# A change to a kernel

A Trainium2 kernel in raw Bass. Each change is traced through the code before it is run; then its result is given, and at the end why.

## The inputs

From the reference program:

~~~python
D_MODEL = 1024
BATCH = 1
SEQ = 512
DEPTH = 2
N_MIXERS = 2
N_HGRN_LAYERS = (DEPTH + 1) // 2
N_ATTN_LAYERS = DEPTH // 2
HGRN_EXPAND = 128
HGRN_HEADS = D_MODEL // HGRN_EXPAND
HGRN_KEY_DIM = HGRN_EXPAND
HGRN_VAL_DIM = D_MODEL // HGRN_HEADS
HGRN_QK_WIDTH = HGRN_HEADS * HGRN_KEY_DIM
HGRN_V_WIDTH = HGRN_HEADS * HGRN_VAL_DIM
HGRN_IN_WIDTH = 2 * HGRN_QK_WIDTH + 2 * HGRN_V_WIDTH
HGRN_CHUNK = 64
ATTN_HEAD_DIM = 128
DILATED_GROUPS = ((128, 1), (512, 4), (2048, 16))
HEADS_PER_GROUP = 4
N_GROUPS = len(DILATED_GROUPS)
ATTN_HEADS = HEADS_PER_GROUP * N_GROUPS
ATTN_WIDTH = ATTN_HEADS * ATTN_HEAD_DIM
ROPE_THETA = 10000.0
D_FF = ((8 * D_MODEL // 3 + 255) // 256) * 256
NORM_EPS = 1e-6
DEPTH_2 = 1
D_RNN = D_MODEL
RG_HEADS = 4
RG_BLOCK = D_RNN // RG_HEADS
RG_C = 8.0
CONV4_WIDTH = 4
D_CONV = D_MODEL
CONV3_WIDTH = 3
D_FF_2 = ((8 * D_MODEL + 3 * 256 - 1) // (3 * 256)) * 256
PLE_DIM = 256
EPS = 1e-6
W_IN = sum(IN_SPLITS)
_drawn_inputs = setup_inputs
def setup_inputs(seed=0):
    out = dict(first_inputs(seed))
    for name, value in second_inputs(seed + 1).items():
        if name != "x":
            out[name + "_2"] = value
    return out
def setup_inputs(seed=0):
    import zlib
    import numpy as np
    out = dict(_drawn_inputs(seed))
    spreads = {}
    factors = {'hgrn_out_norm': 3.08,
     'b_rg_r_2': 61.482,
     'b_rg_i_2': 32.893,
     'g_ple_2': 7.301,
     'norm_ffn': 3.586,
     'attn_w_qkv': 3.229,
     'attn_w_out': 3.226}
    for name, (base, spread) in spreads.items():
        noise = np.random.default_rng([zlib.crc32(name.encode()), seed]).standard_normal(out[name].shape)
        drawn = base * np.exp(spread * noise) if base else spread * noise
        out[name] = __import__('jax').numpy.asarray(drawn.astype(out[name].dtype))
    for name, factor in factors.items():
        out[name] = (out[name] * factor).astype(out[name].dtype)
    return out
~~~

## The kernel

This version passes the check below. Parts that the changes do not touch are left out, as marked.

~~~python
from contextlib import ExitStack
import itertools
import numpy as np
import concourse.bass as bass
from concourse import mybir
F32 = mybir.dt.float32
F32R = mybir.dt.float32r
U8 = mybir.dt.uint8
ALU = mybir.AluOpType
ACT = mybir.ActivationFunctionType
AX_X = mybir.AxisListType.X
P = 128
HP = P // 2
S = 512
DM = 1024
KC = DM // P
DFF = 2816
FT = DFF // P
TT = S // P
HG = 8
AH = 12
GH = 4
PLE = 256
PANEL = 2048
HALF = PANEL // KC
LEAST_BLOCK = 16
CUT = 32
LEVELS = (64, 32, 16, 8, 4, 2, 1)
EPS = 1e-6
ATT_SCALE = 128 ** -0.5
MASKED = -1e30
RG_C = 8.0
V_NORM = 0
V_LB = V_NORM + 9 * KC
V_HG = V_LB + 3 * KC
V_C4W = V_HG + 1
V_C4B = V_C4W + 4 * KC
V_BR = V_C4B + KC
V_BI = V_BR + KC
V_LAM = V_BI + KC
V_C3W = V_LAM + KC
V_ALL = V_C3W + 3 * KC
def panel_plan():
    at, first = 0, {}
    for name, n in (("f", 4), ("q", 4), ("i", 4), ("g", 4), ("hgrn_out", 4),
                    ("up0", FT), ("down0", 12),
                    ("a0", 6), ("a1", 4), ("a2", 4), ("v1", 2), ("v2", 2), ("attn_out", 8),
                    ("up1", FT), ("down1", 12),
                    ("rx", 4), ("cx", 8), ("rg", 2), ("bg", 8), ("yg", 8), ("rg_out", 4),
                    ("up2", FT), ("down2", 12), ("ple", 1), ("gate", 4)):
        first[name] = at
        at += n
    first["end"] = at
    return first
def group_plan():
    at, first = 0, {}
    for name, n in (("f", 4), ("q", 4), ("i", 4), ("g", 4), ("hgrn_out", 4),
                    ("up0", FT), ("down0", 4),
                    ("a0", 6), ("a1", 4), ("a2", 4), ("v1", 2), ("v2", 2), ("attn_out", 4),
                    ("up1", FT), ("down1", 4),
                    ("rx", 4), ("cx", 8), ("rg", 8), ("bg", 8), ("yg", 8), ("rg_out", 4),
                    ("up2", FT), ("down2", 4), ("ple", 4), ("gate", 4)):
        first[name] = at
        at += n
    return first
SQ0 = [KC * m for m in range(5)] + [KC * (m + 1) for m in range(5, 8)]
GAIN = [V_NORM + KC * m for m in range(5)] + [V_NORM + KC * (m + 1) for m in range(5, 8)]
TWIN = 4
HALVED = 4
WARM = 10
def splits_before(m):
    return m - 1 + (m > TWIN)
PAN = panel_plan()
GRP = group_plan()
PAIRS = HG // 2
STEPS = len(LEVELS) + 1
def mixer_order():
    f, q, i, g = PAN["f"], PAN["q"], PAN["i"], PAN["g"]
    order = [f, q, i, i + 1, i + 2, i + 3]
    for k in range(1, PAIRS):
        order += [f + k, q + k, g + k - 1]
    return order + [g + PAIRS - 1]
MIX = mixer_order()
HOUT = len(MIX)
LATE_HEADS = 5
TWO_LEVELS = 2
LEVEL_SLICES = ((0, 4, 3, 3, 3, 3, 3, 5), (0, 3, 3, 3, 3, 4, 3, 5), (0, 4, 3, 3, 3, 3, 2, 3), (0, 3, 2, 3, 2, 2, 2, 1))
HEAD_STEPS = {1: ((0, 0),), 2: ((0, 1),), 3: ((0, 2),), 4: ((0, 3), (1, 0)), 5: ((1, 1),), 6: ((1, 2),), 7: ((1, 3),)}
SLICES_BEFORE = [0] + list(itertools.accumulate(n for row in LEVEL_SLICES for n in row))
def at_f(p):
    return 6 + 3 * (p - 1) if p else 0
def at_q(p):
    return at_f(p) + 1
def at_g(p):
    return 8 + 3 * p if p < PAIRS - 1 else HOUT - 1
class Chain:
    def __init__(self, eng, sem):
        self.eng, self.sem, self.base, self.k, self.i, self.per = eng, sem, 0, 0, None, 0
    def now(self):
        return self.base + self.k if self.i is None else self.per * self.i + (self.base + self.k)
    def step(self, ins):
        ins.then_inc(self.sem, 1)
        self.k += 1
    def settle(self):
        self.eng.wait_ge(self.sem, self.now())
    def link(self, ins):
        self.step(ins)
        self.settle()
    def enter(self, i, per):
        self.base += self.k
        self.k, self.i, self.per = 0, i, per
    def leave(self, n):
        assert self.k == self.per, f"{self.k} steps in the body, {self.per} stated"
        self.base += self.per * n
        self.k, self.i = 0, None
FIRST_CUTS = (0, 1, 2, 4, 6, KC)
FIRST_PIECES = list(zip(FIRST_CUTS, FIRST_CUTS[1:]))
FAC_LO = 32
ROWS = 2 * CUT + GH
def row_of(hd):
    return CUT * (hd // GH) + hd % GH
def build(nc, wall, x_t, p_t, vecs_d, ident_d, cs_d, lmask_d, amask_d, sel_d, out_t):
    with ExitStack() as ctx:
        UNIT = 4 * S
        def sb(name, shape, dt=F32):
            return ctx.enter_context(nc.sbuf_tensor(name, shape, dt))
        def sem(name):
            return ctx.enter_context(nc.semaphore(name))
        h = sb("h", [P, KC, S])
        raw = sb("raw", [P, 2, PANEL])
        w_hi = sb("w_hi", [P, 2, PANEL], F32R)
        w_lo = sb("w_lo", [P, 2, PANEL], F32R)
        sq = sb("sq", [P, 2, S])
        region = {"un": (nc.sbuf_base + 31) // 32 * 32, "sq": (nc.sbuf_base + 31) // 32 * 32 - 2 * UNIT}
        un = sb("un", [P, 2, S])
        ssq = sb("ssq", [P, S])
        region["ssq2"] = (nc.sbuf_base + 31) // 32 * 32
        ssq2 = sb("ssq2", [P, S])
        rstd2 = sb("rstd2", [P, S])
        rstd = sb("rstd", [P, S])
        rcol = sb("rcol", [P, 2 * TT])
        ones_r = sb("ones_r", [P, P], F32R)
        ones = ones_r[:].bitcast(F32)
        ident = sb("ident", [P, P])
        vecs = sb("vecs", [P, V_ALL])
        eps = sb("eps", [P, 1])
        lb = sb("lb", [P, 6, KC])
        spl = sb("spl", [P, 6, KC])
        lmask = sb("lmask", [P, len(LEVELS) + 1, P], U8)
        amask = sb("amask", [P, 4, P])
        region["sel"] = (nc.sbuf_base + 31) // 32 * 32
        sel = sb("sel", [P, GH, P])
        cols = sb("cols", [P, 8, TT])
        k_endt, state = (t[:, 0:3 * P].rearrange("p (c d) -> p c d", d=P) for t in (ssq, ssq2))
        mst, lst = (t[:, 0:ROWS * TT].rearrange("p (g n) -> p g n", n=TT) for t in (ssq2, rstd2))
        sb("pad", [P, 16 + 2 * AH * TT])
        region["u"] = (nc.sbuf_base + 31) // 32 * 32
        sb("region_u", [P, 2 * KC * S])
        region["a"] = (nc.sbuf_base + 31) // 32 * 32
        sb("region_a", [P, 2 * FT * S])
        def place(name, where, unit, shape, dt=F32):
            return nc.alloc_sbuf_tensor_at(name, shape, dt, offset=region[where] + int(unit * UNIT))
        u_hi = place("u_hi", "u", 0, [P, KC, S], F32R)
        u_lo = place("u_lo", "u", KC, [P, KC, S], F32R)
        act_hi = place("act_hi", "a", 0, [P, FT, S], F32R)
        act_lo = place("act_lo", "a", FT, [P, FT, S], F32R)
        o_hi = place("o_hi", "a", 0, [P, HG, S], F32R)
        forget = place("forget", "a", 6, [P, 2 * S])
        o_lo = place("o_lo", "a", 8, [P, HG, S], F32R)
        query = place("query", "a", 14, [P, 2 * S])
        q_dec = [place(f"q_dec{e}", "a", 16 + 2 * e, [P, 2 * S]) for e in range(2)]
        key = [place(f"key{e}", "a", 20 + 2 * e, [P, 2 * S]) for e in range(2)]
        decay = [place(f"decay{e}", "a", 24 + 2 * e, [P, 2 * S]) for e in range(2)]
        val = place("val", "a", 28, [P, TT, DM])
        gate = place("gate", "a", 36, [P, 4, S])
        scores_of_pair = [place(f"score_pair{e}", "a", 40 + 2 * e, [P, 2 * S]) for e in range(2)]
        key_next = place("key_next", "a", 4, [P, 2 * S])
        q_next = place("q_next", "a", 12, [P, 2 * S])
        scores = [scores_of_pair[n // 2][:, (n % 2) * S:(n % 2 + 1) * S] for n in range(4)]
        lmask_f = place("lmask_f", "a", 41, [P, len(LEVELS) + 1, P])
        first_raw = [place(f"first_raw{p}", "a", 16 + 20 * p, [P, PANEL]) for p in range(2)]
        first_whi = [place(f"first_whi{p}", "a", 28 - 28 * p, [P, PANEL], F32R) for p in range(2)]
        first_wlo = [place(f"first_wlo{p}", "a", 32 - 24 * p, [P, PANEL], F32R) for p in range(2)]
        first_sq = place("first_sq", "a", 20, [P, KC, S])
        aqk = place("aqk", "a", 0, [P, 2 * AH, S])
        av = place("av", "a", 24, [P, 3, TT, S])
        o_raw = place("o_raw", "a", 0, [P, AH, S])
        ao_hi = place("ao_hi", "a", 12, [P, AH, S], F32R)
        ao_lo = place("ao_lo", "a", 24, [P, AH, S], F32R)
        cs = place("cs", "a", 36, [P, 2, S])
        rot = place("rot", "a", 38, [P, 2, S])
        s_ab = [place("s_a", "a", 40, [P, TT, P]), place("s_b", "a", 41, [P, TT, P])]
        av_moved = [place(f"av_moved{n}", *(("un", n - 2) if n // 2 else ("a", 42 + n)), [P, S]) for n in range(TT)]
        pt_a = place("pt_a", "a", 42, [P, TT, P])
        pt_b = place("pt_b", "a", 43, [P, TT, P])
        sel_r = place("sel_r", "sel", 0, [P, GH, P], F32R)
        erow = place("erow", "a", 12, [GH, 3, S])
        fac = place("fac", "a", 36, [P, 3, S], F32R)
        trow = place("trow", "a", 39, [GH, S])
        x4 = place("x4", "a", 0, [P, KC, S])
        x4_hi = place("x4_hi", "a", 8, [P, KC, S], F32R)
        x4_lo = place("x4_lo", "a", 16, [P, KC, S], F32R)
        rr = place("rr", "a", 24, [P, KC, S])
        cc = place("cc", "a", 32, [P, KC, S])
        m2 = place("m2", "a", 8, [P, KC, S])
        m_hi = place("m_hi", "a", 8, [P, KC, S], F32R)
        m_lo = place("m_lo", "a", 16, [P, KC, S], F32R)
        asq = place("asq", "a", 40, [P, 2, S])
        gel = place("gel", "a", 42, [P, 2, S])
        side = place("side", "a", 0, [P, KC, S])
        late_gate = place("late_gate", "a", 8, [P, S // 2])[:]
        sq8 = place("sq8", "a", 16, [P, KC, S])
        sum_hi = [place(f"sum_hi{a}", where, 0, [P, S], F32R) for a, where in enumerate(("sq", "un"))]
        sum_lo = [place(f"sum_lo{a}", where, 1, [P, S], F32R) for a, where in enumerate(("sq", "un"))]
        kept_hi = place("kept_hi", "a", 24, [P, 2, P], F32R)
        kept_lo = place("kept_lo", "a", 25, [P, 2, P], F32R)
        p_hi = place("p_hi", "ssq2", 0, [P, 2, S], F32R)
        p_lo = place("p_lo", "un", 0, [P, 2, S], F32R)
        PB = [ctx.enter_context(nc.psum_tensor(f"bank{i}", [P, S], F32)) for i in range(8)]
        MS = PB[4]
        def pair(g):
            return PB[2 * (g % 2)], PB[2 * (g % 2) + 1]
        def token_bank(n_th, t):
            return PB[6 + t] if n_th == 0 and t < 2 else PB[(2, 3, 6, 7)[t]] if n_th == 2 else PB[t]
        raw_loaded = [sem("raw_loaded0"), sem("raw_loaded1")]
        x_loaded = [sem(f"x_loaded{j}") for j in range(KC // 2)]
        vecs_loaded = sem("vecs_loaded")
        p_loaded = sem("p_loaded")
        const_loaded = sem("const_loaded")
        cs_loaded = sem("cs_loaded")
        out_stored = sem("out_stored")
        hi_ready = sem("hi_ready")
        lo_ready = sem("lo_ready")
        panel_done = sem("panel_done")
        group_free = sem("group_free")
        consts_ready = sem("consts_ready")
        waits_apart = sem("waits_apart")
        act_chain = sem("act_chain")
        dve_chain = sem("dve_chain")
        masks_ready = sem("masks_ready")
        h_ready = sem("h_ready")
        sq_ready = sem("sq_ready")
        sum_added = sem("sum_added")
        sum_turned = sem("sum_turned")
        sum_folded = sem("sum_folded")
        sum_upper = sem("sum_upper")
        sum_split = sem("sum_split")
        ms_ready = sem("ms_ready")
        columns_done = sem("columns_done")
        columns_scaled = sem("columns_scaled")
        rstd_ready = sem("rstd_ready")
        gains_joined = sem("gains_joined")
        first_loaded = [[sem(f"first_loaded{p}_{n}") for n in range(len(FIRST_PIECES))] for p in range(2)]
        x0_loaded = sem("x0_loaded")
        first_hi = sem("first_hi")
        first_lo = sem("first_lo")
        out_lo = sem("out_lo")
        osq_upper = sem("osq_upper")
        osq_split = sem("osq_split")
        o_made = sem("o_made")
        ohi_made = sem("ohi_made")
        uhi_ready = sem("uhi_ready")
        u_ready = sem("u_ready")
        sgin_ready = sem("sgin_ready")
        sg_ready = sem("sg_ready")
        r4_ready = sem("r4_ready")
        t5_ready = sem("t5_ready")
        r5_ready = sem("r5_ready")
        fin_ready = sem("fin_ready")
        qin_ready = sem("qin_ready")
        gin_ready = sem("gin_ready")
        query_ready = sem("query_ready")
        gate_ready = sem("gate_ready")
        forget_ready = sem("forget_ready")
        key_ready = sem("key_ready")
        tok_done = sem("tok_done")
        pin_ready = sem("pin_ready")
        bin_ready = sem("bin_ready")
        yin_ready = sem("yin_ready")
        act_ready = sem("act_ready")
        fsig_ready = sem("fsig_ready")
        lev_done = sem("lev_done")
        lev_free = sem("lev_free")
        first_dec = sem("first_dec")
        qdec_ready = sem("qdec_ready")
        qnext_ready = sem("qnext_ready")
# ... lines 287 to 360 left out
        def turn_of(m, a):
            return (un if m == TWIN and a == 0 else sq)[0:HP, 1, :]
        def wait_apart(eng, s, value):
            eng.wait_ge(s, value)
            eng.sem_inc(waits_apart, 1)
        def vec(first, j):
            return vecs[:, first + j:first + j + 1]
        def vec_i(first, i, step, s):
            return vecs[:, bass.ds(i * step + (first + s), 1)]
        def span_of(l):
            return 1 << (l - 1)
# ... lines 372 to 377 left out
        def halves_of(t, l):
            m = span_of(l)
            b = t.rearrange("p (n c) -> p n c", c=2 * m)
            return b[:, :, 0:m], b[:, :, m:2 * m]
        def later_half(t, l):
            m = span_of(l)
            return t.rearrange("p (a n c) -> p a n c", a=2 * TT, c=2 * m)[:, :, :, m:2 * m]
        def levels_at(p, l):
            if p >= TWO_LEVELS or l < 2 or p == 0 and l < 4:
                return (l,)
            return (l - 1, l) if l % 2 else ()
        def ahead(p, l):
            return l > 1 and l % 2 and l in levels_at(p, l) and len(levels_at(p, l)) == 2
        def next_at(p, l):
            return (STEPS // 2 - 1) * p + l // 2 - 1
        def quarters_of(t, l):
            b = t.rearrange("p (n c) -> p n c", c=4 * span_of(l))
            return [b[:, :, k * span_of(l):(k + 1) * span_of(l)] for k in range(4)]
        def level_mask(l):
            m = span_of(l)
            t = lmask[:, LEVELS.index(m), :].rearrange("p (a n c) -> p a n c", a=1, c=2 * m)[:, :, :, m:2 * m]
            return t.to_broadcast([P, 2 * TT, P // (2 * m), m])
        def beside_rows(m, b, odd):
            return slice(2 * m * b + m * odd, 2 * m * b + m * odd + m)
        def level_bank(l):
            return PB[5 + l % 2]
        def ends_of(p, l):
            t = decay_at(p, l).rearrange("p (n two) -> p n two", two=2)
            to = [P, S // span_of(l), span_of(l)]
            return t[:, :, 0:1].to_broadcast(to), t[:, :, 1:2].to_broadcast(to)
        def quarter_end(p, l, k):
            t = decay_at(p, l).rearrange("p (n four) -> p n four", four=4)
            return t[:, :, k:k + 1].to_broadcast([P, S // (2 * span_of(l)), span_of(l)])
        def late_head(p, l):
            if l == 5 and p:
                return 2 * p - 2
            if l == 1 and p > 1:
                return 2 * p - 3
        def tail_bank(hd):
            return PB[5] if hd == HG - 1 else PB[7]
        def root_bank(hd):
            return PB[6] if hd == HG - 1 else MS
        def key_bank(hd):
            return PB[hd - 1] if hd >= HG - 2 else tail_bank(hd)
        def root_of(hd):
            return rstd if hd == HG - 1 else rstd2
        def keys_turned(hd):
            t = decay[0][:, 0:3 * P].rearrange("p (c d) -> p c d", d=P)
            return t if hd == HG - 1 else k_endt
        def states_of(hd):
            t = decay[0][:, S:S + 3 * P].rearrange("p (c d) -> p c d", d=P)
            return t if hd == HG - 1 else state
        def score_bank(hd):
            return PB[5] if hd < GH else PB[5 + hd % 2]
        def turn_bank(hd):
            return PB[7] if hd < GH or hd % 2 == 0 else MS
        def weigh_bank(hd):
            return PB[7] if hd < GH else PB[(4, 5, 6, 7, 2, 3, 2, 3)[hd - GH]]
        def factor_bank(hd):
            return PB[(5, 6, 7, 4)[hd % 4]]
        def scores_of(hd):
            return s_ab[0 if hd < GH else hd % 2]
        def turned_scores(hd):
            return pt_a[:] if hd < GH else aqk[:, AH + hd, :].rearrange("p (n c) -> p n c", c=P)
        def row_bank(g):
            t = PB[5][CUT * g:CUT * g + GH, :]
            return by_residue(t, g) if g else in_order(t)
        def inverse_row():
            return PB[7][0:GH, :]
        def in_order(t, g=1):
            if g == 2:
                return t.rearrange("p (a b r) -> p a b r", b=TT, r=TT)
            return t.rearrange("p (a r) -> p a r", r=TT)
        def lrow(g):
            return ssq[0:GH, :] if g == 2 else sq[0:GH, g, :]
        def by_four(t):
            return t.rearrange("p (a r) -> p r a", r=TT)
        def by_residue(t, g=1):
            if g == 2:
                return t.rearrange("p (r b a) -> p a b r", r=TT, b=TT)
            return t.rearrange("p (r a) -> p a r", r=TT)
        def blocks_of(hd):
            at = hd // 2 % 2 * TT * CUT
            return s_ab[hd % 2][:].rearrange("p n c -> p (n c)")[:, at:at + TT * CUT]
        def by_tile(t):
            return t.rearrange("p (r a) -> p r a", r=TT)
        def qk_banks(g, t):
            return (PB[6], PB[7]) if (g, t) == (0, 2) else (PB[0], PB[1]) if (g, t) == (0, 3) else pair(GRP[f"a{g}"] + t)
        def rg_banks(q):
            return [PB[n] for n in ((4, 5), (6, 7), (0, 1), (2, 3))[q]]
        def side_weights(w):
            return w[:, PAN["ple"] % 2, :].rearrange("p (k c) -> p k c", c=DM)
        def tokens(t):
            return slice(t * S // 2, (t + 1) * S // 2)
        def part_bank(t, j):
            if t and j < 6:
                return PB[j + 1]
            return pair(GRP["gate"] + (2 if t else j // 2))[j % 2]
        def sum_bank(t):
            return PB[7] if t else MS
        def parts_before(t, j):
            return HALVED * t + j
        def ple_banks(q):
            return (PB[5], PB[6]) if q == 2 else pair(GRP["ple"] + q)
        def rx_banks(t):
            return [PB[n] for n in ((0, 1), (2, 3), (6, 7), (4, 5))[t]]
# ... lines 484 to 496 left out
            def first_weights(n):
                a, b = FIRST_PIECES[n]
                for p in range(2):
                    sp.dma_start(first_raw[p][:, a * HALF:b * HALF], wall[MIX[p]][:, a * HALF:b * HALF])\
                        .then_inc(first_loaded[p][n], 16)
# ... lines 502 to 549 left out
        def _(pool):
# ... lines 551 to 601 left out
            def head_lower(hd):
                pool.wait_ge(osq_upper, hd + 1)
                nc.gpsimd.tensor_tensor(sum_lo[1][:], sq[:, hd % 2, :], sum_hi[1][:].bitcast(F32), ALU.subtract)\
                    .then_inc(osq_split, 1)
# ... lines 606 to 620 left out
            for p in range(PAIRS):
                lo_piece(6 + 3 * p, 0, 4) if p == 0 else lo_piece(6 + 3 * p, 2, 4)
                if p < TWO_LEVELS:
                    fold_keys(p, 1)
                    lo_piece(7 + 3 * p, 0, 4)
# ... lines 626 to 677 left out
        def _(act):
            ch = Chain(act, act_chain)
            def af(out, in_, func, **k):
                return nc.scalar.activation(out, in_, func, **k)
# ... lines 682 to 701 left out
            def gain_of(m, j):
                return vec(GAIN[m] + (KC if m == TWIN else 0), j)
# ... lines 704 to 712 left out
            def turned_sums(m):
                for a in range(2 if m == TWIN else 1):
                    act.wait_ge(sum_added, SQ0[m] + (2 * KC - 1 + a if m == TWIN else KC))
                    af(turn_of(m, a), (ssq2 if a else ssq)[HP:P, :], ACT.Copy).then_inc(sum_turned, 1)
            def upper_sums(m):
                for a in range(2 if m == TWIN else 1):
                    act.wait_ge(sum_folded, splits_before(m) + a + 1)
                    af(sum_hi[a][0:HP, :], (ssq2 if a else ssq)[0:HP, :], ACT.Copy).then_inc(sum_upper, 1)
# ... lines 721 to 736 left out
            def column_scale():
                act.wait_ge(columns_done, 1)
                bank = PB[5][:, 0:2 * TT * CUT].rearrange("p (k c) -> p k c", c=CUT)
                af(rcol[:], bank[:, :, 0], ACT.Copy).then_inc(columns_scaled, 1)
                act.wait_ge(columns_scaled, 1)
# ... lines 742 to 772 left out
            def first_squares(j):
                af(first_sq[:, j, :], h[:, j, :], ACT.Square).then_inc(sq_ready, 1)
# ... lines 775 to 796 left out
            def sigmoids(p):
                act.wait_ge(fin_ready, p + 1)
                af(forget[:], forget[:], ACT.Sigmoid).then_inc(fsig_ready, 1)
            def queries(p):
                act.wait_ge(qin_ready, p + 1)
                af(query[:], query[:], ACT.Silu).then_inc(query_ready, 1)
            def gates(p):
                act.wait_ge(gin_ready, p + 1)
                t = gate[:, 2 * p % 4:2 * p % 4 + 2, :]
                af(t, t, ACT.Silu).then_inc(gate_ready, 1)
# ... lines 807 to 836 left out
            def root_log(hd):
                act.wait_ge(oms_done, hd + 1)
                if 0 < hd < HG - 1:
                    act.wait_ge(orstd_ready, hd)
                ch.step(af(root_of(hd)[:], root_bank(hd)[:], ACT.Ln, bias=eps[:, 0:1], scale=1.0 / P))
            def root_exp(hd):
                ch.settle()
                af(root_bank(hd)[:], root_of(hd)[:], ACT.Exp, scale=-0.5).then_inc(orstd_ready, 1)
            def tail(hd, step):
                if step == 0:
                    keys_by_token(hd)
                elif step == 2:
                    head_squares(hd)
            def head_upper(hd):
                act.wait_ge(o_made, hd - (HG - 2) + 1)
                af(o_hi[:, hd, :], root_bank(hd)[:], ACT.Copy).then_inc(ohi_made, 1)
            for p in range(PAIRS):
                if 0 < p < PAIRS - 1:
                    conv(7 + 3 * p)
                for l in range(1, STEPS):
# ... lines 857 to 871 left out
                    if p < PAIRS - 1 and l == 3:
                        conv(8 + 3 * p)
                    if p < PAIRS - 1 and l == (4 if p < TWO_LEVELS else 3):
                        sigmoids(p + 1)
                    if p < PAIRS - 1 and l == 5:
# ... lines 877 to 937 left out
            def attended(hd):
                act.wait_ge(pv_done, hd + 1)
                af(in_order(o_raw[:, hd, :], hd // GH), by_residue(weigh_bank(hd)[:], hd // GH), ACT.Copy)\
                    .then_inc(oraw_ready, 1)
            def weighted_upper(hd):
                act.wait_ge(prod_ready, hd + 1)
                af(ao_hi[:, hd, :], factor_bank(hd)[:], ACT.Copy).then_inc(aohi_ready, 1)
# ... lines 945 to 1050 left out
            def multipliers(a):
                act.wait_ge(m2_ready, 4 * a + 4)
                nc.scalar.preload_act_table(ACT.Sqrt)
                t = m2[:, 4 * a:4 * a + 4, :]
                af(t, t, ACT.Sqrt).then_inc(mult_ready, 1)
# ... lines 1056 to 1115 left out
            def part_gate(t, j):
                act.wait_ge(pin_ready, parts_before(t, j) + 1)
                b = part_bank(t, j)[:, tokens(t)]
                af(late_gate if (t, j) == (1, 7) else b, b, ACT.Tanh, scale=0.5).then_inc(sgate_ready, 1)
            def part_square(t, j):
                act.wait_ge(h_ready, KC * 7 + parts_before(t, j) + 1)
                af(sq8[:, j, tokens(t)], h[:, j, tokens(t)], ACT.Square).then_inc(sq_ready, 1)
            def last_log(t):
                act.wait_ge(ms_ready, 8 + t)
                ch.link(af(rstd[:, tokens(t)], sum_bank(t)[:, tokens(t)], ACT.Ln, bias=eps[:, 0:1], scale=1.0 / DM))
            def last_factor(t):
                af(sum_bank(t)[:, tokens(t)], rstd[:, tokens(t)], ACT.Exp, scale=-0.5).then_inc(rstd_ready, 1)
# ... lines 1128 to 1156 left out
        def _(dve):
# ... lines 1158 to 1160 left out
            def lower(m, j):
                dve.wait_ge(uhi_ready, KC * m + j + 1)
                stt(u_lo[:, j, :], h[:, j, :], vec(GAIN[m] + (KC if m == TWIN else 0), j), u_hi[:, j, :].bitcast(F32),
                    ALU.mult, ALU.subtract).then_inc(u_ready, 1)
# ... lines 1165 to 1195 left out
            def scaled_pair(g, tiles, ready, before):
                for c in range(2):
                    tt(tiles[c], pair(g)[c][:], rstd[:], ALU.mult).then_inc(ready, 1)
                dve.wait_ge(ready, before + 2)
                dve.sem_inc(group_free, 1)
# ... lines 1201 to 1222 left out
            def first_sums(j):
                total = PB[6][:]
                dve.wait_ge(sq_ready, j + 1)
                if j == 1:
                    tt(total, first_sq[:, 0, :], first_sq[:, 1, :], ALU.add).then_inc(sum_added, 2)
                elif j:
                    dve.wait_ge(sum_added, j)
                    tt(total if j < KC - 1 else ssq[:], total, first_sq[:, j, :], ALU.add).then_inc(sum_added, 1)
            lower(0, 0)
            lower(0, 1)
            row = [vecs[:, V_LB + KC * k:V_LB + KC * (k + 1)] for k in range(3)]
            lam = vecs[:, V_LAM:V_LAM + KC]
            ch.link(tt(lb[:, 3, :], row[0], row[1], ALU.max))
            ch.link(tt(lb[:, 3, :], lb[:, 3, :], row[2], ALU.max))
            for k in range(3):
                ins = tt(lb[:, k, :], row[k], lb[:, 3, :], ALU.subtract)
            ins.then_inc(lb_in, 1)
            ch.link(ts(spl[:, 2, :], lam, -1.0, None, ALU.mult))
            ch.link(ts(spl[:, 0, :], spl[:, 2, :], 0.0, None, ALU.max))
            tt(spl[:, 1, :], lam, spl[:, 2, :], ALU.min).then_inc(lb_in, 1)
            for j in range(KC):
                if j + 2 < KC:
                    lower(0, j + 2)
                first_sums(j)
            twin = vecs[:, GAIN[TWIN] + KC:GAIN[TWIN] + 2 * KC]
            tt(twin, vecs[:, GAIN[TWIN]:GAIN[TWIN] + KC], twin, ALU.mult).then_inc(gains_joined, 1)
            dve.wait_ge(lb_exp, 1)
            ch.link(tt(lb[:, 3, :], lb[:, 0, :], lb[:, 1, :], ALU.add))
            ch.link(tt(lb[:, 3, :], lb[:, 3, :], lb[:, 2, :], ALU.add))
            ch.link(nc.vector.reciprocal(lb[:, 4, :], lb[:, 3, :]))
            ch.link(tt(lb[:, 0, :], lb[:, 0, :], lb[:, 4, :], ALU.mult))
            ch.link(ts(lb[:, 1, :], lb[:, 0, :], -1.0, 1.0, ALU.mult, ALU.add))
            dve.wait_ge(rstd_ready, 1)
            def both_scaled(n, t, ready, before):
                for c in range(2):
                    ins = tt(t[:, c * S:(c + 1) * S], pair(n)[c][:], rstd[:], ALU.mult)
                ins.then_inc(ready, 1)
                dve.wait_ge(ready, before + 1)
                dve.sem_inc(group_free, 1)
            def forget_in(p):
                dve.wait_ge(panel_done, at_f(p) + 1)
                if p:
                    dve.wait_ge(kend_ready, (STEPS - 1) * (p - 1) + 1)
                    dve.wait_ge(decay_made, (STEPS - 1) * (p - 1) + 1)
                both_scaled(at_f(p), forget, fin_ready, p)
            def forgets(p):
                dve.wait_ge(fsig_ready, p + 1)
                for a in range(2):
                    t = forget[:, a * S:(a + 1) * S]
                    ins = ts(t, t, lb[:, 1, 2 * p + a:2 * p + a + 1], lb[:, 0, 2 * p + a:2 * p + a + 1], ALU.mult, ALU.add)
                ins.then_inc(forget_ready, 1)
            def keys(p):
                dve.wait_ge(forget_ready, p + 1)
                if p > 1:
                    dve.wait_ge(ket_done, 2 * p - 2)
                ts(key[p % 2][:], forget[:], -1.0, 1.0, ALU.mult, ALU.add).then_inc(key_ready, 1)
            def query_in(p):
                dve.wait_ge(panel_done, at_q(p) + 1)
                if p:
                    dve.wait_ge(lev_done, 2 * STEPS * (p - 1) + 2)
                both_scaled(at_q(p), query, qin_ready, p)
            def first_decay(p):
                dve.wait_ge(query_ready, p + 1)
                if p > 1:
                    dve.wait_ge(o_done, 2 * p - 2)
                tt(q_dec[p % 2][:], query[:], forget[:], ALU.mult).then_inc(first_dec, 1)
            def fold_queries(p, l):
                dve.wait_ge(lev_done, 2 * STEPS * p + 2 * l + 2)
                if l == 1:
                    dve.wait_ge(first_dec, p + 1)
                else:
                    dve.wait_ge(qdec_ready, (STEPS - 1) * p + l - 1)
                    dve.wait_ge(decay_made, (STEPS - 1) * p + l - 1)
                high = halves_of(q_dec[p % 2], l)[1]
                tt(high, high, ends_of(p, l)[0], ALU.mult).then_inc(qdec_ready, 1)
            def next_queries(p, l):
                dve.wait_ge(qdec_ready, (STEPS - 1) * p + l - 1)
                dve.wait_ge(decay_made, (STEPS - 1) * p + l - 1)
                to, t = quarters_of(q_next[:], l), quarters_of(q_dec[p % 2][:], l)
                cp(to[2], t[2]).then_inc(qnext_ready, 1)
                tt(to[3], t[3], quarter_end(p, l, 2), ALU.mult).then_inc(qnext_ready, 1)
            def next_keys(p, l):
                dve.wait_ge(kend_ready, (STEPS - 1) * p + l - 1)
                dve.wait_ge(decay_made, (STEPS - 1) * p + l - 1)
                to, t = quarters_of(key_next[:], l), quarters_of(key[p % 2][:], l)
                cp(to[1], t[1]).then_inc(knext_ready, 1)
                tt(to[0], t[0], quarter_end(p, l, 1), ALU.mult).then_inc(knext_ready, 1)
            def gate_in(p):
                n = at_g(p)
                dve.wait_ge(panel_done, n + 1)
                both_scaled(n, gate[:, 2 * p % 4:2 * p % 4 + 2, :].rearrange("p c s -> p (c s)"), gin_ready, p)
            def take_products(p):
                dve.wait_ge(lev_done, 2 * STEPS * p + 2)
                for b in range(P // CUT):
                    at = slice(CUT * b, CUT * (b + 1))
                    bank = PB[5][at, 0:2 * TT * CUT].rearrange("p (n c) -> p n c", c=CUT)
                    s3 = scores_of_pair[p % 2][at, :].rearrange("p (n c) -> p n c", c=P)[:, :, at]
                    own = lmask[at, len(LEVELS):len(LEVELS) + 1, at].to_broadcast([CUT, 2 * TT, CUT])
                    ins = nc.vector.copy_predicated(s3, own, bank)
                ins.then_inc(lev_free, 2)
            def take_level(p, l):
                n = 2 * STEPS * p + 2 * l
                dve.wait_ge(lev_done, n + 2)
                dve.wait_ge(lev_free, n)
                m = span_of(l)
                if m >= CUT:
                    to = scores_of_pair[p % 2][:].rearrange("p (n two c) -> p n two c", two=2, c=P)
                    for b in range(P // (2 * m)):
                        for odd in range(2):
                            taken = level_bank(l)[beside_rows(m, b, odd), 0:TT * m].rearrange("p (n c) -> p n c", c=m)
                            ins = cp(to[beside_rows(m, b, 0), :, odd, 2 * m * b + m:2 * m * (b + 1)], taken)
                    ins.then_inc(lev_free, 2)
                    return
                bank = level_bank(l)[:].rearrange("p (a n c) -> p a n c", a=2 * TT, c=span_of(l))
                nc.vector.copy_predicated(later_half(scores_of_pair[p % 2][:], l), level_mask(l), bank)\
                    .then_inc(lev_free, 2)
            def chunk_states(hd):
                bank, to = tail_bank(hd), states_of(hd)
                ends = decay_at(hd // 2, STEPS)[:, (hd % 2) * TT:(hd % 2 + 1) * TT]
                dve.wait_ge(kv_done, hd + 1)
                dve.wait_ge(decay_made, (STEPS - 1) * (hd // 2 + 1))
                if hd:
                    dve.wait_ge(o_done, hd if hd < HG - 1 else hd - 1)
                ch.link(cp(to[:, 0, :], bank[:, 0:P]))
                for c in range(1, 3):
                    ins = stt(to[:, c, :], to[:, c - 1, :], ends[:, c:c + 1], bank[:, c * P:(c + 1) * P],
                              ALU.mult, ALU.add)
                    if c == 1:
                        ch.link(ins)
                ins.then_inc(states_ready, 1)
            def head_taken(hd):
                dve.wait_ge(osq_ready, hd + 1)
                dve.wait_ge(gate_ready, hd // 2 + 1)
                t = gate[:, hd % 4, :]
                stt(t, tail_bank(hd)[:], vec(V_HG, 0), t, ALU.mult, ALU.mult).then_inc(on_ready, 1)
            def head_normed(hd):
                dve.wait_ge(on_ready, hd + 1)
                dve.wait_ge(orstd_ready, hd + 1)
                out = root_bank(hd)[:]
                ch.link(tt(out, out, gate[:, hd % 4, :], ALU.mult))
                ch.link(cp(o_hi[:, hd, :], out))
                tt(o_lo[:, hd, :], out, o_hi[:, hd, :].bitcast(F32), ALU.subtract).then_inc(oh_ready, 1)
            def last_squares_lower(hd):
                dve.wait_ge(osq_upper, hd + 1)
                tt(sum_lo[1][:], sq[:, hd % 2, :], sum_hi[1][:].bitcast(F32), ALU.subtract).then_inc(osq_split, 1)
            def last_made(hd):
                dve.wait_ge(on_ready, hd + 1)
                dve.wait_ge(orstd_ready, hd + 1)
                out = root_bank(hd)[:]
                tt(out, out, gate[:, hd % 4, :], ALU.mult).then_inc(o_made, 1)
            def last_lower(hd):
                dve.wait_ge(ohi_made, hd - (HG - 2) + 1)
                tt(o_lo[:, hd, :], root_bank(hd)[:], o_hi[:, hd, :].bitcast(F32), ALU.subtract).then_inc(oh_ready, 1)
            def tail(hd, step):
                if step == 1:
                    chunk_states(hd)
                elif step == 2:
                    head_taken(hd)
            forget_in(0)
            query_in(0)
            forgets(0)
            keys(0)
            first_decay(0)
            dve.wait_ge(lam_exp, 1)
            ch.link(ts(spl[:, 2, :], spl[:, 1, :], 2.0, None, ALU.add))
            ch.link(nc.vector.reciprocal(spl[:, 3, :], spl[:, 2, :]))
            ch.link(tt(spl[:, 1, :], spl[:, 1, :], spl[:, 3, :], ALU.mult))
            ch.link(tt(spl[:, 2, :], spl[:, 1, :], spl[:, 1, :], ALU.mult))
            ch.link(ts(spl[:, 3, :], spl[:, 2, :], 1.0 / 19, 1.0 / 17, ALU.mult, ALU.add))
            for k in (15, 13, 11, 9, 7, 5, 3, 1):
                ch.link(tt(spl[:, 3, :], spl[:, 3, :], spl[:, 2, :], ALU.mult))
                ch.link(ts(spl[:, 3, :], spl[:, 3, :], 1.0 / k, None, ALU.add))
            ch.link(tt(spl[:, 3, :], spl[:, 3, :], spl[:, 1, :], ALU.mult))
            ch.link(stt(spl[:, 0, :], spl[:, 3, :], 2.0, spl[:, 0, :], ALU.mult, ALU.add))
            ch.link(ts(spl[:, 0, :], spl[:, 0, :], RG_C, None, ALU.mult))
            ts(spl[:, 4, :], spl[:, 0, :], -1.0, None, ALU.mult)
            ts(spl[:, 5, :], spl[:, 0, :], -2.0, None, ALU.mult)
            dve.wait_ge(const_loaded, 80)
            cp(lmask[:], lmask_f[:]).then_inc(masks_ready, 1)
            dve.wait_ge(masks_ready, 1)
            for e in range(2):
                nc.vector.memset(scores_of_pair[e][:], 0.0)
            ch.step(nc.vector.memset(key_next[:], 0.0))
            cp(sel_r[:], sel[:]).then_inc(sel_ready, 1)
            ch.settle()
            def head_step(p, l):
                if p:
                    for e, step in HEAD_STEPS[l]:
                        tail(2 * p - 2 + e, step)
            for p in range(TWO_LEVELS):
                fold_queries(p, 1)
                if p:
                    next_queries(p, 2)
                take_products(p)
                take_level(p, 1)
                if p:
                    next_keys(p, 2)
                    head_step(p, 1)
                    gate_in(p - 1)
                    head_step(p, 2)
                else:
                    fold_queries(p, 2)
                    take_level(p, 2)
                for l in (3, 5):
                    if p or l == 5:
                        fold_queries(p, l - 1)
                    fold_queries(p, l)
                    head_step(p, l)
                    next_queries(p, l + 1)
                    if p or l == 5:
                        take_level(p, l - 1)
                    take_level(p, l)
                    next_keys(p, l + 1)
                    if l == 3:
                        forget_in(p + 1)
                        head_step(p, 4)
                        forgets(p + 1)
                    else:
                        keys(p + 1)
                query_in(p + 1)
                head_step(p, 6)
                take_level(p, 6)
                take_level(p, 7)
                first_decay(p + 1)
                head_step(p, 7)
                if p:
                    head_normed(2 * p - 2)
                fold_queries(p, 6)
                fold_queries(p, 7)
            for p in range(TWO_LEVELS, PAIRS):
                for l in range(1, STEPS):
                    last = p == PAIRS - 1 and l == STEPS - 1
                    if last:
                        take_level(p, l)
                    fold_queries(p, l)
                    if l == 1:
                        take_products(p)
                    elif p < PAIRS - 1 and l == 6:
                        query_in(p + 1)
                    elif p < PAIRS - 1 and l == 7:
                        first_decay(p + 1)
                    if not last:
                        take_level(p, l)
                    if p:
                        for e, step in HEAD_STEPS[l]:
                            tail(2 * p - 2 + e, step)
                        if l == (1 if p < PAIRS - 1 else 2):
                            gate_in(p - 1)
                        if p == PAIRS - 1 and l == 6:
                            gate_in(p)
                    if l == 2 and p > 1:
                        head_normed(2 * p - 3)
                    if p < PAIRS - 1:
                        if l == 3:
                            forget_in(p + 1)
                        elif l == 4:
                            forgets(p + 1)
                        elif l == 5:
                            keys(p + 1)
                    if l == 5 and p:
                        head_normed(2 * p - 2)
            chunk_states(HG - 2)
            chunk_states(HG - 1)
            head_normed(HG - 3)
            for hd in (HG - 2, HG - 1):
                head_taken(hd)
                last_squares_lower(hd)
            for hd in (HG - 2, HG - 1):
                last_made(hd)
                last_lower(hd)
            residual(PAN["hgrn_out"], GRP["hgrn_out"], 1, 0, 1)
            ffn(0, 1, 1)
            def rotate(g, t):
                for c in range(2):
                    j = (t // 2) * AH + GH * g + 2 * (t % 2) + c
                    dve.wait_ge(rot_ready, 2 * (4 * g + t) + c + 1)
                    bank = qk_banks(g, t)[c][:]
                    ch.step(tt(bank, bank, cs[:, 0, :], ALU.mult))
                    ch.link(tt(rot[:, c, :], rot[:, c, :], cs[:, 1, :], ALU.mult))
                    if g:
                        ins = tt(by_tile(aqk[:, j, :]), by_four(bank), by_four(rot[:, c, :]), ALU.add)
                    else:
                        ins = tt(aqk[:, j, :], bank, rot[:, c, :], ALU.add)
                ins.then_inc(qk_ready, 1)
                dve.wait_ge(qk_ready, 4 * g + t + 1)
                dve.sem_inc(group_free, 1)
            def spread(k, n=TT):
                return amask[:, k:k + 1, :].to_broadcast([P, n, P])
            def maxima(hd):
                r = 4 * (hd % 2)
                s_h = scores_of(hd)[:]
                dve.wait_ge(s_done, hd + 1)
                bank = score_bank(hd)[:].rearrange("p (n c) -> p n c", c=P)
                if hd >= 2 * GH:
                    ch.settle()
                    s_h = blocks_of(hd).rearrange("p (n c) -> p n c", c=CUT)
                    bank = score_bank(hd)[:, 0:TT * CUT].rearrange("p (n c) -> p n c", c=CUT)
                    mask = amask[:, 2:3, 0:CUT].to_broadcast([P, TT, CUT])
                else:
                    mask = spread(0)
                ch.step(tt(s_h, bank, mask, ALU.add))
                if hd < GH:
                    prev = PB[6][:, P:S].rearrange("p (n c) -> p n c", c=P)
                    ch.step(tt(s_ab[1][:, 1:TT, :], prev, spread(1, TT - 1), ALU.add))
                ch.settle()
                ch.step(nc.vector.tensor_reduce(mst[:, row_of(hd), :], s_h, AX_X, ALU.max))
                if hd < GH:
                    ch.link(nc.vector.tensor_reduce(cols[:, r + 3, 1:TT], s_ab[1][:, 1:TT, :], AX_X, ALU.max))
                    ch.step(tt(mst[:, row_of(hd), 1:TT], mst[:, row_of(hd), 1:TT], cols[:, r + 3, 1:TT], ALU.max))
                ch.settle()
                ts(cols[:, r + 1, :], mst[:, row_of(hd), :], -ATT_SCALE, None, ALU.mult).then_inc(max_ready, 1)
            def head_sums(hd):
                r = 4 * (hd % 2)
                dve.wait_ge(p_ready, hd + 1)
                if hd < GH:
                    ch.step(tt(lst[:, row_of(hd), 1:TT], lst[:, row_of(hd), 1:TT], cols[:, r + 3, 1:TT], ALU.add))
            def attended(hd):
                dve.wait_ge(pv_done, hd + 1)
                g = hd // GH
                if g == 0:
                    cp(o_raw[:, hd, :], weigh_bank(hd)[:]).then_inc(oraw_ready, 1)
                else:
                    cp(in_order(o_raw[:, hd, :], g), by_residue(weigh_bank(hd)[:], g)).then_inc(oraw_ready, 1)
            def cleared(hd):
                ch.step(nc.vector.memset(turned_scores(hd), 0.0))
            def turned(hd):
                dve.wait_ge(p_ready, hd + 1)
                ch.settle()
                for b in range(TT):
                    rows = slice(CUT * b, CUT * (b + 1))
                    ins = nc.vector.transpose(turned_scores(hd)[rows, :, rows], blocks_of(hd)[rows, :])
                ins.then_inc(blocks_turned, 1)
            dve.wait_ge(cs_loaded, 16)
            dve.wait_ge(rstd_ready, 3)
            for a in range(2):
                ins = tt(cs[:, a, :], cs[:, a, :], rstd[:], ALU.mult)
            ch.link(ins)
            for t in range(4):
                rotate(0, t)
            for g in (1, 2):
                for t in range(4):
                    hd = 4 * (g - 1) + t
                    if hd:
                        rotate(g, t)
                        head_sums(hd - 1)
                    maxima(hd)
                    if hd == 0:
                        rotate(g, t)
                    if 0 < hd <= GH:
                        attended(hd - 1)
            nc.vector.memset(fac[:].bitcast(F32), 0.0).then_inc(fac_zeroed, 1)
            head_sums(7)
            for b in range(TT):
                rows = slice(CUT * b, CUT * (b + 1))
                ins = cp(amask[rows, 2, 0:CUT], amask[rows, 0, rows])
            ch.step(ins)
            maxima(8)
            maxima(9)
            cleared(8)
            cleared(9)
            for hd in (8, 9):
                head_sums(hd)
                turned(hd)
            maxima(10)
            maxima(11)
            cleared(10)
            cleared(11)
            dve.wait_ge(mrows_done, 1)
            ch.link(cp(trow[:], PB[5][0:GH, :]))
            for g in (1, 2):
                ch.link(tt(in_order(trow[:], g), in_order(trow[:], g), row_bank(g), ALU.max))
            for g in range(3):
                ins = tt(in_order(erow[:, g, :], g), row_bank(g), in_order(trow[:], g), ALU.subtract)
            ins.then_inc(row_diff, 1)
            head_sums(10)
            head_sums(11)
            ch.settle()
            dve.sem_inc(sums_ready, 1)
            turned(10)
            turned(11)
            dve.wait_ge(row_exp, 1)
            dve.wait_ge(lrows_done, 1)
            for g in range(3):
                tt(in_order(lrow(g), g), row_bank(g), in_order(erow[:, g, :], g), ALU.mult).then_inc(lrow_ready, 1)
            dve.wait_ge(lrow_ready, 3)
            ch.link(tt(trow[:], lrow(0), lrow(1), ALU.add))
            tt(trow[:], trow[:], lrow(2), ALU.add).then_inc(sums_joined, 1)
            dve.wait_ge(join_inverse, 1)
            for g in range(3):
                tt(erow[:, g, :], erow[:, g, :], inverse_row(), ALU.mult).then_inc(fac_made, 1)
            for g in range(3):
                dve.wait_ge(fac_upper, g + 1)
                tt(fac[FAC_LO:FAC_LO + GH, g, :], erow[:, g, :], fac[0:GH, g, :].bitcast(F32), ALU.subtract)\
                    .then_inc(fac_ready, 1)
            for hd in (6, 7):
                attended(hd)
            def weighted(hd):
                dve.wait_ge(fac_done, hd + 1)
                dve.wait_ge(oraw_ready, hd + 1)
                bank = factor_bank(hd)[:]
                tt(bank, o_raw[:, hd, :], bank, ALU.mult).then_inc(prod_ready, 1)
# ... lines 1624 to 1639 left out
            def rx_scale(t):
                dve.wait_ge(panel_done, PAN["rx"] + t + 1)
                for c in range(2):
                    b = rx_banks(t)[c][:]
                    tt(b, b, rstd[:], ALU.mult).then_inc(rx_scaled, 1)
# ... lines 1645 to 1662 left out
            def x4_lower(t):
                for j in (2 * t, 2 * t + 1):
                    dve.wait_ge(x4_upper, j + 1)
                    tt(x4_lo[:, j, :], x4[:, j, :], x4_hi[:, j, :].bitcast(F32), ALU.subtract).then_inc(x4_ready, 1)
# ... lines 1667 to 1690 left out
            def scan(k):
                if k % 4 == 0:
                    dve.wait_ge(mult_ready, k // 4 + 1)
                ch.link(tt(x4[:, k, :], x4[:, k, :], m2[:, k, :], ALU.mult))
                ch.step(nc.vector.tensor_tensor_scan(rr[:, k, :], rr[:, k, :], x4[:, k, :], 0.0, ALU.mult, ALU.add))
# ... lines 1696 to 1727 left out
            def gated(b, j, n, cut):
                dve.wait_ge(sgate_ready, n + 1)
                ch.link(stt(b[:, cut], b[:, cut], 1.0, side[:, j, cut], ALU.add, ALU.mult))
                stt(h[:, j, cut], b[:, cut], 0.5, h[:, j, cut], ALU.mult, ALU.add).then_inc(h_ready, 1)
# ... lines 1732 to 1753 left out
            def part_scaled(t, j):
                dve.wait_ge(last_part, parts_before(t, j) - HALVED + 1)
                b = part_bank(t, j)[:, tokens(t)]
                tt(b, b, rstd[:, tokens(t)], ALU.mult).then_inc(pin_ready, 1)
            def part_gated(t, j):
                gated(part_bank(t, j), j, parts_before(t, j), tokens(t))
            def part_sums(t, j):
                last_sums(j, parts_before(t, j), tokens(t))
# ... lines 1762 to 1767 left out
            def last_square():
                dve.wait_ge(h_ready, KC * 7 + parts_before(1, 7) + 1)
                x = h[:, 7, tokens(1)]
                tt(sq8[:, 7, tokens(1)], x, x, ALU.mult).then_inc(sq_ready, 1)
# ... lines 1772 to 1805 left out
        def _(pe):
            def mm(out, lhsT, rhs, start=True, stop=True):
                return nc.tensor.matmul(out, lhsT, rhs, start=start, stop=stop, skip_group_check=True)
            def at(c, i, step):
                return c if i is None else i * step + c
# ... lines 1811 to 1938 left out
                def part(t, j, k, v, x, first, last):
                    c, s = j % 2, (PAN["gate"] + j // 2) % 2
                    w = v[:, s, :].rearrange("p (k c) -> p k c", c=HALF)
                    return mm(part_bank(t, j)[:, tokens(t)], w[:, k, c * P:(c + 1) * P], x[:, k, tokens(t)], first, last)
# ... lines 1943 to 1977 left out
            def near(t, n):
                return t[:, n * P:(n + 1) * P]
            def far(t, n):
                return t[:, n::TT]
            def ffn(f, m):
                project(f"up{f}", FT, u_hi, u_lo, m)
                residual(f"down{f}", act_hi, act_lo, (0, 8, 16, FT), (act_ready, FT * f))
# ... lines 1985 to 2003 left out
            def out_step(n, k):
                pe.wait_ge(oh_ready, k + 1)
                pe.wait_ge(out_lo, 4 * (n - HOUT) + k // 2 + 1)
                k_step(n, k, o_hi, o_lo)
            def early_late(bank, k, q, m, b, col):
                early, late = slice(2 * m * b, 2 * m * b + m), slice(2 * m * b + m, 2 * m * (b + 1))
                return mm(bank[early, col + m * b:col + m * (b + 1)], k[:, early], q[:, late])
# ... lines 2011 to 2016 left out
            def level(p, l, a):
                later = ahead(p, l)
                q = query if l == 0 else q_next if later else q_dec[p % 2]
                k = key_next if later else key[p % 2]
                if a == 0 and p < TWO_LEVELS and l > (1 if p else 3):
                    pe.wait_ge(qnext_ready, 2 * next_at(p, l))
                    pe.wait_ge(knext_ready, 2 * next_at(p, l))
# ... lines 2024 to 2179 left out
            def rows(src, done):
                for n in range(TT):
                    ins = nc.tensor.transpose(near(PB[5][0:ROWS, :], n), src[:, :, n], ident[:])
                ins.then_inc(done, 1)
# ... lines 2184 to 2203 left out
            def beside_a2(n):
                if n == 1:
                    weigh(3)
# ... lines 2207 to 2315 left out
def _tiles(v):
    return np.asarray(v).reshape(-1, P).T
def _panel(w, ks, cols):
    t = np.asarray(w).reshape(-1, P, w.shape[-1])[list(ks)][:, :, cols]
    t = t.transpose(1, 0, 2).reshape(P, -1)
    return np.pad(t, ((0, 0), (0, PANEL - t.shape[1])))
def _panels(i):
    def cols(*starts):
        return np.concatenate([np.arange(c, c + P) for c in starts])
    def whole(w, first, n):
        return [_panel(w, range(KC), cols(first + 256 * k, first + 256 * k + P)) for k in range(n)]
    def paired(w, a, b, n):
        return [_panel(w, range(KC), cols(a + P * k, b + P * k)) for k in range(n)]
    def by_tokens(w, first, n):
        return [_panel(w, range(4 * s, 4 * s + 4), np.arange(first + S * k, first + S * (k + 1)))
                for k in range(n) for s in range(2)]
    def cut(w, cuts):
        return [_panel(w, range(a, b), cols(256 * k, 256 * k + P))
                for k in range(4) for a, b in zip(cuts, cuts[1:])]
    def ffn(w_in, w_down):
        return paired(w_in, 0, DFF, FT), cut(w_down, (0, 8, 16, FT))
# ... lines 2337 to 2374 left out
def kernel(**inputs):
# ... lines 2376 to 2385 left out
    args = [nc.dram_tensor(k, a.shape, mybir.dt.from_np(a.dtype), kind="ExternalInput").ap()
            for k, a in arrays.items()]
    out = nc.dram_tensor("out_t", (DM, S), F32, kind="ExternalOutput").ap()
# ... lines 2389 to 2392 left out
~~~

## The check

Each version is built for the chip and then run in the instruction-level simulator with its race detector on. The run must end, and the outputs must be finite and agree with the reference within bounds. A version can fail by a data race, a semaphore race, a deadlock, NaN or inf, wrong values, a read of memory that it has not written, or a refusal by the build. The simulator fills memory that was never written with NaN and refuses most reads of bytes that still belong to an earlier tile.

## Change 1, to the kernel above

~~~diff
--- before.py
+++ after.py
@@ -83,7 +83,7 @@
 MIX = mixer_order()
 HOUT = len(MIX)
 LATE_HEADS = 5
-TWO_LEVELS = 2
+TWO_LEVELS = 3
 LEVEL_SLICES = ((0, 4, 3, 3, 3, 3, 3, 5), (0, 3, 3, 3, 3, 4, 3, 5), (0, 4, 3, 3, 3, 3, 2, 3), (0, 3, 2, 3, 2, 2, 2, 1))
 HEAD_STEPS = {1: ((0, 0),), 2: ((0, 1),), 3: ((0, 2),), 4: ((0, 3), (1, 0)), 5: ((1, 1),), 6: ((1, 2),), 7: ((1, 3),)}
 SLICES_BEFORE = [0] + list(itertools.accumulate(n for row in LEVEL_SLICES for n in row))
@@ -1420,6 +1420,8 @@
                     head_step(p, 1)
                     gate_in(p - 1)
                     head_step(p, 2)
+                    if p > 1:
+                        head_normed(2 * p - 3)
                 else:
                     fold_queries(p, 2)
                     take_level(p, 2)
~~~

### Trace

1. Hunk one sets `TWO_LEVELS` from 2 to 3. Pair 2 moves to the two-level DVE loop, and `levels_at`, `ahead`, the ACT sigmoid slot and PE's `q_next`/`key_next` waits all change. Touched: PB[5]/PB[6], `q_next`, `key_next`, `qnext_ready`, `knext_ready`. Hunk two adds `head_normed(2 * p - 3)` for `p > 1`: it touches MS (PB[4]), `gate`, `o_hi`, `o_lo`, `oh_ready`.

2. Which trips change? `PAIRS` is 4 and `STEPS` is 8, so the first loop runs p=0,1,2 and the second only p=3. For p=2, `levels_at` gives (1), (), (2,3), (), (4,5), (), (6,7), as for p=1. For p=3 it stays single.

3. Do the `next` counts match? `next_at(p, l)` is 3p + l//2 - 1. Pair 0 makes l=4,6: numbers 1,2. Pair 1 makes 3,4,5 and pair 2 makes 6,7,8. Each `next_queries` call adds 2, so totals reach 4, 10, 16. PE's `wait_ge(qnext_ready, 2 * next_at(p, l))` asks for 12, 14, 16 in pair 2, which equals the producers exactly; keys likewise.

4. Are any heads lost or doubled? Pair 1 ends with `head_normed(0)`. Pair 2 calls the added `head_normed(1)`, then `head_normed(2)` at its end. Pair 3 calls 3 at l=2 and 4 at l=5; 5, 6 and 7 follow. Eight heads in order: without hunk two head 1 would be missing, so `oh_ready` stays complete.

5. Does new `q_next`/`key_next` use collide? `key_next` occupies units 4-6 of region a, which are `o_hi` heads 4 and 5; `q_next` occupies 12-14, which are `o_lo` heads 4 and 5. Heads 4 and 5 are written in pair 3 or later. PE's final read is `level(2, 7)`, and `take_level(2, 7)` waits `lev_done` 32+16=48 on DVE before those writes. The overlap is therefore ordered. Pair 2's own heads, 1 and 2, write units 1, 2, 9 and 10.

6. Is `q_next` overwritten while PE reads it? `next_queries(2, 2)` follows `take_level(1, 7)`, which had waited for that level. `next_queries(2, 4)` follows `fold_queries(2, 3)`, whose `lev_done` wait is 32+8=40. The l=6 copy follows `fold_queries(2, 5)` at 44. `key_next` is written after the corresponding takes. Stale quarters are finite, from the memset or earlier writes, and takes are masked or block-limited.

7. Can the DVE stop on panels? `forget_in(3)` needs `panel_done` 13. Row 2 slices accumulate 4, 7, 10, 13, 16, 18, 21: panel 12 ends inside l=3 and panel 13 at l=5's end. The DVE asks after l=3 and after l=5 respectively, so neither asks for a later slice. Row 1 reaches 9 at l=3 and 16 at l=5. The three slices of `g` left for pair 3 fit its first three, and `gate_in(2)` is at l=2.

8. Pair reuse: `keys(3)` waits `ket_done` 4, heads 2 and 3, whose key steps are l=1 and l=4. `first_decay(3)` waits `o_done` 4; head 3 step 2 is l=6, before levels 6 and 7 are taken. Both precede their waits. `forget_in(3)` asks for 15 of `kend_ready` and `decay_made`, the first fold of pair 2.

9. Does the added `head_normed(1)` block? It needs `on_ready` 2, given by `head_taken(1)` at pair 1's l=6, and `orstd_ready` 2. `late_head(2, 1)` is head 1, so its root belongs to l=1, while `take_level(2, 1)`, `next_keys(2, 2)` and `gate_in(1)` are already issued. `gate_in(1)` needs panel 11, complete after row 1. Gate slot 1 is not rewritten until `gate_in(2)`. The exact ACT, pool and PE slots in l=1, including `head_lower(1)` against `fold_keys(2, 1)`, are left out; no printed wait closes a cycle.

10. MS: head 1's normalisation precedes head 2's root work at l=5, and head 2's precedes pair 3's l=1 root. The DVE chain inside `head_normed` uses `ch.link`, so its dependent accesses are waited for, as the Trainium skill's vector page requires despite the DRAIN. One PSUM input per DVE instruction holds: `out` is PSUM and `gate` SBUF.

11. Weighing: the riskiest new access is `key_next`/`q_next` in pair 2 above the later outputs of heads 4 and 5; the `lev_done` 48 wait in `take_level(2, 7)` closes it. Remaining doubt is a cross-engine cycle in left-out l=1 lines. The forecast is a pass.

Verdict before the run: it passes the check (chance of passing: 75 in 100).

### Result

The version passed the check.

## Why change 1 passed

A near version deadlocked:

~~~text
DeadlockException: Deadlock detected!
simulate(): machine quiescent with 8 timeline(s) still parked — deadlock:
  Core 0: PE waits for DVE, DVE waits for PE.
  The program has branches, so an instruction said to be still to come may never run.
  Core 0: PE is stuck at I-5850 (EventSemaphore, just before kernel.py:1808): oh_ready (Sem187) is 1 and must be >= 2. DVE I-2640 (TensorTensor, kernel.py:1364) would add 1, but comes 19 instructions after I-2613, where DVE is stuck; 5 more instructions would add to it.
[cut]
~~~

From that version to this one:

~~~diff
--- before.py
+++ after.py
@@ -1421,4 +1421,6 @@
                     gate_in(p - 1)
                     head_step(p, 2)
+                    if p > 1:
+                        head_normed(2 * p - 3)
                 else:
                     fold_queries(p, 2)
~~~

The most fragile point is the count on `oh_ready` after pair 2 moves to the first DVE loop. That loop ended each pair `if p:` with only `head_normed(2 * p - 2)`. The odd head came from the second loop's `if l == 2 and p > 1: head_normed(2 * p - 3)`, which now runs only for pair 3.

The added `head_normed(2 * p - 3)` under `if p > 1` gives head 1 in pair 2. The order becomes 0 (pair 1), 1 and 2 (pair 2), 3 and 4 (pair 3), then 5, 6, 7: eight increments.

The near version lacks exactly that call. Its message shows `oh_ready` at 1, PE needing 2, one coming DVE increment and "5 more": 1 + 1 + 5 = 7, one head short. The next increment would be head 2's, 19 instructions beyond where DVE is stuck. PE likely needed head 1 finished before reusing MS for head 2, since `root_bank` gives both heads MS and `late_head(2, 5)` is 2. That PE line and the DVE's own wait are not shown.

The rule comes from the code and the message: a wait must be reachable from increments that do not themselves need the waiter. With `TWO_LEVELS` at 2 the second loop supplied head 1 in pair 2.

On a chip. No chip run of this version is shown, and a pass in the simulator leaves that open.

The trace in hindsight. The forecast was right. Step 4 decided it by running both loops head by head and finding that head 1 would otherwise be missing; step 10 added the MS reuse by head 2.

Recounts agree: `qnext_ready` totals 4, 10, 16 against waits 12, 14, 16 in pair 2; `lev_done` 40, 44 and 48; `panel_done` 13; `kend_ready` 15; `on_ready` 2.

Step 9 left the unseen ACT, pool and PE slots at l=1 open, and step 7 inferred when slices are issued from `LEVEL_SLICES` alone. Step 6's finite stale quarters also rested on unseen reads. The pass settles these for the simulator.

To carry over. When a constant moves an iteration from one loop to another, list every call that iteration made in the old loop, recount the semaphore it raises, and check that each call still comes before the waits that need it.
